# A change to a kernel

A Trainium2 kernel in raw Bass. Each change is traced through the code before it is run; then its result is given, and at the end why.

## The inputs

From the reference program:

~~~python
D_MODEL = 1024
BATCH = 1
SEQ = 1024
DEPTH = 1
DEC_BATCH = 1
DEC_SEQ = 32
PAST_LEN = 1024
CHUNK = 64
HA = 8
DKA = 128
DVA = 128
CONV_W = 4
QK_A = HA * DKA
VA = HA * DVA
C_CONV = 2 * QK_A + VA
HB = 8
DHB = 64
WB = HB * DHB
BAND_CHUNKS = 8
BAND_PAST = BAND_CHUNKS * CHUNK
REL_MIN = -(CHUNK - 1)
REL_MAX = 128
N_REL = REL_MAX - REL_MIN + 1
O_Z = C_CONV
O_B = O_Z + VA
O_A = O_B + HA
O_QKV_B = O_A + HA
O_GATE = O_QKV_B + 3 * WB
N_IN = O_GATE + 2 * D_MODEL
N_GROUPS = 4
EXP_PER_GROUP = 4
N_EXPERTS = N_GROUPS * EXP_PER_GROUP
D_EXPERT = 256
TOP_K = 2
ALPHA = (2 * DEPTH) ** 0.25
BETA_INIT = (8 * DEPTH) ** -0.25
LN_EPS = 1e-5
RMS_EPS = 1e-6
kernel_name = 'hybrid_streaming_encoder_step'
~~~

The reference program's inputs, by name, type and shape:

~~~text
x_prompt: float32 [1, 1024, 1024]
x_sample: float32 [1, 32, 1024]
c_prompt: float32 [1, 1024]
c_sample: float32 [1, 1024]
state_conv_a: float32 [1, 1, 3, 3072]
state_gdn: float32 [1, 1, 8, 128, 128]
cache_k_b: float32 [1, 1, 512, 8, 64]
cache_v_b: float32 [1, 1, 512, 8, 64]
ln_in_g: float32 [1024]
ln_in_b: float32 [1024]
w_mod: float32 [1, 1024, 6144]
b_mod: float32 [1, 6144]
w_in: float32 [1, 1024, 7696]
conv_w: float32 [1, 4, 3072]
a_log: float32 [1, 8]
dt_bias: float32 [1, 8]
gdn_norm_w: float32 [1, 128]
rel_bias: float32 [1, 8, 192]
w_up_a: float32 [1, 1024, 1024]
w_up_b: float32 [1, 512, 1024]
w_out: float32 [1, 1024, 1024]
ln1_g: float32 [1, 1024]
ln1_b: float32 [1, 1024]
w_rg: float32 [1, 1024, 4]
b_rg: float32 [1, 4]
w_re: float32 [1, 1024, 16]
b_re: float32 [1, 16]
w_gate_e: float32 [1, 16, 1024, 256]
w_up_e: float32 [1, 16, 1024, 256]
w_down_e: float32 [1, 16, 256, 1024]
ln2_g: float32 [1, 1024]
ln2_b: float32 [1, 1024]
~~~

## The kernel

This version passes the check below. Parts that the changes do not touch are left out, as marked.

~~~python
from contextlib import ExitStack
import numpy as np
import concourse.bass as bass
from concourse import mybir
F32 = mybir.dt.float32
F32R = mybir.dt.float32r
ALU = mybir.AluOpType
ACT = mybir.ActivationFunctionType
AX = mybir.AxisListType
P = 128
D = 1024
KD = D // P
PR = 1024
SR = 32
ROWS = PR + SR
TILES = PR // P + 1
PAD = TILES * P
NJ = 3
NW = ROWS // NJ
PIN = PR - 2 * NW
HA = 8
CH = 64
# ... lines 23 to 25 left out
CONVW = RAW - (CW - 1)
SCONV = PR + CW - 1
HB = 8
DHB = 64
# ... lines 30 to 36 left out
ROW_SECTIONS = (2, 4, 3, 5)
MAXCH = 32
TCH = MAXCH + 4
RING = 4
# ... lines 41 to 46 left out
C_ID, C_CUM, C_ONE, C_NEG, C_M16, C_MOFF, C_CH0, C_CH1, C_BLK, C_VAL, C_SUM, C_IOTA = range(12)
# ... lines 48 to 50 left out
def rows_of(t):
    return P if t < TILES - 1 else SR
class Chain:
    def __init__(self, eng, sem, base=0):
        self.eng, self.sem, self.base, self.n = eng, sem, base, 0
    def mark(self, ins):
        ins.then_inc(self.sem, 1)
        self.n += 1
    def wait(self, n=None):
        self.eng.wait_ge(self.sem, self.base + (self.n if n is None else n))
    def link(self, ins):
        self.mark(ins)
# ... lines 63 to 65 left out
class Core:
    def __init__(self, nc, ctx, dram):
        self.nc, self.ctx, self.d = nc, ctx, dram
        self.used = []
    def h(self, k, lo, hi):
        return [m[:, k, lo:hi] for m in self.hT]
    def ones(self):
        return self.consts[:, C_ONE, :].unsqueeze(1).to_broadcast([P, KD, P])
    def sem(self, name):
        s = self.nc.alloc_semaphore(name=name)
        self.used.append(s)
        return s
# ... lines 78 to 87 left out
            self.nc.release_semaphore(s)
def sb(nc, ctx, name, shape, dtype=F32):
    return ctx.enter_context(nc.sbuf_tensor(name, shape, dtype))
def plain(ap):
    return ap.bitcast(F32)
def split_matmul(pe, out, lhsT, rhs, start, stop):
    (lh, ll), (rh, rl) = lhsT, rhs
    pe.matmul(out, lh, rh, start=start, stop=False)
    pe.matmul(out, lh, rl, start=False, stop=False)
    return pe.matmul(out, ll, rh, start=False, stop=stop)
def ln_stats(st, x, rows, stats, mv):
    half = D // 2
    for i in range(2):
        st.mark(st.eng.bn_stats(stats[0:rows, i * 6:i * 6 + 6], x[0:rows, i * half:(i + 1) * half]))
    st.wait()
# ... lines 103 to 126 stand in the diff
        x = [sb(nc, ctx, f"x{i}", [P, D]) for i in range(NX)]
        lng = sb(nc, ctx, "lng", [P, D])
        lnb = sb(nc, ctx, "lnb", [P, D])
        wba = sb(nc, ctx, "wba", [P, KD, BA])
        wba2 = [sb(nc, ctx, f"wba_{n}", [P, KD, BA], F32R) for n in ("high", "low")]
        baT = sb(nc, ctx, "baT", [BA, ROWS])
        stats = sb(nc, ctx, "stats", [P, 12])
        mv = sb(nc, ctx, "mv", [P, TILES, 2])
        std = sb(nc, ctx, "std", [P, TILES])
        rstd = sb(nc, ctx, "rstd", [P, TILES])
        ba = sb(nc, ctx, "ba", [P, TILES, BA])
        y = sb(nc, ctx, "y", [P, 4, TILES, HA])
        gv = sb(nc, ctx, "gv", [P, TILES, HA])
        eps = sb(nc, ctx, "eps", [P, 1])
        psm = [ctx.enter_context(nc.psum_tensor(f"psm{i}", [P, 512], F32)) for i in range(2)]
        ps = [ctx.enter_context(nc.psum_tensor(f"psx{i}", [P, KD, P], F32)) for i in range(2)]
        psb = ctx.enter_context(nc.psum_tensor("psba", [P, 512], F32))
# ... lines 144 to 152 stand in the diff
            c.sem("n_" + n) for n in ("chain", "eps", "baT", "sigin", "sig", "g", "cum", "ein", "e", "acts"))
# ... lines 154 to 182 stand in the diff
                    if 1 <= t and t - 1 + NX < TILES:
# ... lines 184 to 201 stand in the diff
                    if t < TILES:
                        act.wait_ge(stat_done, t + 1)
                        act.activation(std[0:rows_of(t), t:t + 1], mv[0:rows_of(t), t, 1:2], ACT.Sqrt,
                                       bias=eps[0:rows_of(t), :]).then_inc(std_done, 1)
                    u = t - NX + 1
                    if 0 <= u < TILES:
                        s = 0 if u < TILES - 1 else 1
                        act.wait_ge(cols, 1)
                        act.wait_ge(xT, u + 1)
                        if u >= 2:
                            act.wait_ge(hT_done, u - 1)
                        for k in range(KD):
                            a = act.activation(hx[u % 2][:, k, 0:rows_of(u)], ps[u % 2][:, k, 0:rows_of(u)],
                                               ACT.Identity, bias=modc[:, 0 * KD + k, s:s + 1],
                                               scale=modc[:, 1 * KD + k, s:s + 1])
                        a.then_inc(hx_done, 1)
                act.wait_ge(sig_in, 1)
                act.activation(y[:, 0, :, :], ba[:, :, 0:HA], ACT.Sigmoid).then_inc(sig, 1)
                act.activation(y[:, 2, :, :], y[:, 2, :, :], ACT.Exp, scale=-1.0).then_inc(acts, 1)
                act.wait_ge(acts, 1)
                act.activation(y[:, 2, :, :], y[:, 2, :, :], ACT.Ln, bias=c.one[:, :]).then_inc(sig, 1)
                act.wait_ge(e_in, 1)
                act.activation(y[:, 0, :, :], y[:, 0, :, :], ACT.Exp).then_inc(e_done, 1)
                act.activation(y[:, 1, :, :], y[:, 1, :, :], ACT.Exp).then_inc(e_done, 1)
                for r in range(2):
                    act.activation(y[:, 2 + r, :, :],
                                   psg[:, (2 + r) * TILES * HA:(3 + r) * TILES * HA].rearrange("p (t h) -> p t h", h=HA),
# ... lines 229 to 235 stand in the diff
                    pool.tensor_tensor(xt[0:r, :], xt[0:r, :], lng[0:r, :], ALU.mult).then_inc(xg, 1)
                    pool.wait_ge(xg, t + 1)
                    pool.tensor_tensor(xt[0:r, :], xt[0:r, :], lnb[0:r, :], ALU.add).then_inc(x0_done, 1)
# ... lines 239 to 281 stand in the diff
                                      c.consts[0:BA, C_ID, 0:BA])
                tr.then_inc(ba_T, 1)
                pe.wait_ge(g_ready, 1)
                for i, m in enumerate((C_CUM, C_BLK, C_CH0, C_CH1)):
                    mm = pe.matmul(psg[:, i * TILES * HA:(i + 1) * TILES * HA], c.consts[:, m, :],
                                   gv[:, :, :].rearrange("p t h -> p (t h)"), start=True, stop=True)
                mm.then_inc(cum_ready, 1)
            @block.vector
            def _(dve):
                st = Chain(dve, dchain)
                st.mark(dve.memset(c.one[:, :], 1.0))
                st.mark(dve.memset(ba[:, :, :], 0.0))
                dve.memset(eps[:, :], LN_EPS).then_inc(eps_set, 1)
                def norm(t):
                    r, xt = rows_of(t), x[t % NX]
                    dve.wait_ge(x_in[t % NX], 16 * (t // NX + 1))
                    ln_stats(st, xt, r, stats, mv[:, t, :])
                    dve.tensor_copy(rstd[0:r, t:t + 1], mv[0:r, t, 0:1]).then_inc(stat_done, 1)
                    dve.wait_ge(std_done, t + 1)
                    dve.wait_ge(stat_done, t + 1)
# ... lines 302 to 340 stand in the diff
                dve.wait_ge(ba_T, 1)
                st.mark(dve.tensor_copy(ba[:, 0:TILES - 1, :],
                                        psb[:, 0:(TILES - 1) * BA].rearrange("p (t c) -> p t c", c=BA)))
                st.link(dve.tensor_copy(ba[0:SR, TILES - 1, :], psb[0:SR, (TILES - 1) * BA:TILES * BA]))
                st.link(dve.tensor_tensor(y[:, 1, :, :], ba[:, :, HA:2 * HA],
                                          c.adt[:, 1, :].unsqueeze(1).to_broadcast([P, TILES, HA]), ALU.add))
                st.link(dve.tensor_scalar(y[:, 3, :, :], y[:, 1, :, :], 0.0, None, ALU.max))
                dve.scalar_tensor_tensor(out=flat2(y[:, 2, :, :]), in0=flat2(y[:, 3, :, :]), scalar=2.0,
                                         in1=flat2(y[:, 1, :, :]), op0=ALU.mult, op1=ALU.subtract).then_inc(sig_in, 1)
                dve.wait_ge(sig, 2)
                st.wait()
                valid = c.consts[:, C_VAL, 0:TILES].unsqueeze(2).to_broadcast([P, TILES, HA])
                tok = [c.tok[:, :, q, :].rearrange("p h t -> p t h") for q in range(NQ)]
                st.mark(dve.tensor_tensor(tok[Q_BETA], y[:, 0, :, :], valid, ALU.mult))
                st.link(dve.tensor_tensor(y[:, 1, :, :], y[:, 2, :, :], y[:, 3, :, :], ALU.add))
                st.link(dve.tensor_tensor(y[:, 1, :, :], y[:, 1, :, :],
                                          c.adt[:, 0, :].unsqueeze(1).to_broadcast([P, TILES, HA]), ALU.mult))
# ... lines 358 to 363 left out
                pg = [psg[:, i * n:(i + 1) * n].rearrange("p (t h) -> p t h", h=HA) for i in range(2)]
# ... lines 365 to 372 left out
def phase_deltanet(nc, c):
# ... lines 374 to 379 left out
    with ExitStack() as ctx:
# ... lines 381 to 404 left out
        bank = [ctx.enter_context(nc.psum_tensor(f"bk{i}", [P, 512], F32)) for i in range(8)]
        pj, stg, aux, obank = bank[0:2], bank[2:5], bank[5:8], (bank[7], bank[2])
        s = {n: c.sem("g_" + n) for n in (
# ... lines 408 to 423 left out
        with nc.Block() as block:
# ... lines 425 to 471 left out
            def _(act):
                def take(hh, n):
                    b, j = n // NJ, n % NJ
                    act.wait_ge(s["pj_ready"], JOBS * hh + n + 1)
                    if j == 0 and not isinstance(hh, int) or j == 0 and hh > 0:
                        if b < 3:
                            act.wait_ge(s["raw_used"], 3 * (hh - 1) + b + 1)
                        else:
                            act.wait_ge(s["z_used"], hh)
                    src = pj[n % 2]
                    if b == 3:
                        a = act.activation(rawz[:, j * NW:(j + 1) * NW], src[:, 0:NW], ACT.Copy)
                    elif j < 2:
                        a = act.activation(raw[b][:, CW - 1 + j * NW:CW - 1 + (j + 1) * NW], src[:, 0:NW], ACT.Copy)
                    else:
                        act.activation(raw[b][:, SOFF:SOFF + SR], src[:, PIN:NW], ACT.Copy)
                        a = act.activation(raw[b][:, CW - 1 + 2 * NW:CW - 1 + PR], src[:, 0:PIN], ACT.Copy)
                    a.then_inc(s["pj_taken"], 1)
                def head(h, last):
# ... lines 491 to 493 left out
                    for b in range(3):
# ... lines 495 to 498 left out
                        if not last:
                            take(h + 1, 2 * b)
                            take(h + 1, 2 * b + 1)
                    for b in range(2):
                        if b == 1:
                            act.wait_ge(s["qn"], 2 * h + 1)
                        for j in range(NJ):
                            act.wait_ge(s["ss"], 2 * NJ * h + b * NJ + j + 1)
                            act.activation(rinv[:, j * NW:(j + 1) * NW], aux[j][:, 0:NW], ACT.Ln,
# ... lines 508 to 517 left out
                    if not last:
                        for n in range(6, 9):
                            take(h + 1, n)
# ... lines 521 to 525 left out
                    for t in range(TILES):
                        r = rows_of(t)
                        act.wait_ge(s["o"], TILES * h + t + 1)
                        act.activation(obuf[0:r, t, :], obank[t % 2][0:r, 0:P], ACT.Copy).then_inc(s["o_taken"], 1)
                        if not last and t in (4, 7):
                            take(h + 1, 9 if t == 4 else 10)
# ... lines 532 to 536 left out
                    if not last:
                        take(h + 1, 11)
                act.wait_ge(s["init"], 1)
                for n in range(JOBS):
                    take(0, n)
# ... lines 542 to 546 left out
            def _(pool):
                def split(h, b):
                    pool.wait_ge(s["w_raw"], 16 * (4 * h + b) + 16)
                    if not isinstance(h, int) or h > 0:
                        pool.wait_ge(s["pj_ready"], JOBS * (h - 1) + NJ * (b + 1))
                    hi, lo = (m[:, :, :] for m in w2[b])
                    raw_w = wraw[:, :, :]
                    pool.tensor_tensor(hi, raw_w, c.ones(), ALU.mult).then_inc(s["w_high"], 1)
                    pool.wait_ge(s["w_high"], 4 * h + b + 1)
                    pool.tensor_tensor(lo, raw_w, plain(hi), ALU.subtract).then_inc(s["w_split"], 1)
                def head(h, splits):
                    for b in (2, 3):
                        if splits >= 2:
                            split(h + 1, b)
                    pool.wait_ge(s["hq"], h + 1)
                    pool.tensor_tensor(Q[:, :].rearrange("p (t n) -> p t n", n=P),
                                       c.consts[:, C_ONE, :].unsqueeze(1).to_broadcast([P, TILES, P]),
# ... lines 564 to 566 left out
                    pool.tensor_tensor(zs[:, :], zs[:, :], nw[:, 0:1].to_broadcast([P, ROWS]), ALU.mult).then_inc(s["zn"], 1)
# ... lines 568 to 580 left out
                    for dst, src, stage in ((Q, A0T, T_A), (A1T, A0T, BT)):
                        for g in range(NGRP):
                            pool.wait_ge(s["st_dve"], st_base(h) + NGRP * stage + g + 1)
                            pool.tensor_tensor(grp3(dst, g), grp3(src, g), eye, ALU.add).then_inc(s["st_pool"], 1)
# ... lines 585 to 592 left out
            def _(pe):
                def product(hh, n):
# ... lines 595 to 598 left out
                    for k in range(KD):
                        mm = split_matmul(pe, pj[n % 2][:, 0:NW], [m[:, k, :] for m in w2[b]],
                                          c.h(k, j * NW, (j + 1) * NW), start=(k == 0), stop=(k == KD - 1))
                        if k == KD - 1:
                            mm.then_inc(s["pj_ready"], 1)
# ... lines 604 to 607 left out
                def head(h, last):
# ... lines 609 to 612 left out
                    def stage(n, mms):
                        for g in range(NGRP):
                            pe.wait_ge(s["st_dve"], st_base(h) + NGRP * (n - 1) + g + 1)
                            for t in range(G3 * g, G3 * g + G3):
                                mm = mms(t, stg[g][:, (t - G3 * g) * P:(t - G3 * g + 1) * P])
                            mm.then_inc(s["st_ready"], 1)
# ... lines 619 to 622 left out
                    def turn(m):
                        return lambda t, out: pe.transpose(out, tl(m, t), c.consts[:, C_ID, :])
# ... lines 625 to 662 left out
                    for i in range(2 * NGRP):
# ... lines 664 to 667 left out
                        for t in range(G3 * g, G3 * g + G3):
                            lhsT, rhs = ((kb, A0T), (A0T, bv))[i % 2]
                            mm = pe.matmul(aux[i % 2][:, (t - G3 * g) * P:(t - G3 * g + 1) * P],
                                           tl(lhsT, t), tl(rhs, t), start=True, stop=True)
                        mm.then_inc(s["wk_ready"], 1)
# ... lines 673 to 676 left out
                    for n in range(NCHUNK):
                        t, r = n // 2, n % 2
                        lo, hi = r * CH, r * CH + CH
# ... lines 680 to 699 left out
                        mm = pe.matmul(obank[t % 2][lo:hi, 0:P], PT[lo:hi, t * P + lo:t * P + hi],
                                       u[lo:hi, t % 2, :], start=False, stop=True)
                        if r == 1 or n == NCHUNK - 1:
                            mm.then_inc(s["o"], 1)
# ... lines 704 to 714 left out
            def _(dve):
                PER = 14
                def head(h):
# ... lines 718 to 723 left out
                    for b in range(3):
# ... lines 725 to 729 left out
                        for k in range(1, CW):
                            ins = dve.scalar_tensor_tensor(out=cvb, in0=raw[b][:, k:k + CONVW],
# ... lines 732 to 735 left out
                            else:
                                ins.then_inc(s["conv"], 1)
# ... lines 738 to 746 left out
                    def take(n, op):
                        for g in range(NGRP):
                            ready(n, g)
                            op(g).then_inc(s["st_dve"], 1)
                    def copy(m):
                        return lambda g: dve.tensor_copy(grp(m, g), stg[g][:, 0:W3])
                    def add(m):
# ... lines 754 to 760 left out
                    def decay(g):
                        dve.wait_ge(s["st_act"], 2 * NGRP * h + g + 1)
                        for t, ps in tiles(g):
                            ins = dve.scalar_tensor_tensor(out=Dm[:, t * P:(t + 1) * P], in0=ps,
# ... lines 765 to 770 left out
                    def split(g):
                        for t, ps in tiles(g):
                            for m, mask in ((A0, C_M16), (nN, C_MOFF)):
                                ins = dve.scalar_tensor_tensor(out=m[:, t * P:(t + 1) * P], in0=ps,
                                                               scalar=hq[:, Q_NBETA, t:t + 1], in1=c.consts[:, mask, :],
                                                               op0=ALU.mult, op1=ALU.mult)
                        return ins
# ... lines 778 to 804 left out
                    for n in range(NCHUNK):
                        t, r = n // 2, n % 2
                        lo, hi = r * CH, r * CH + CH
# ... lines 808 to 812 left out
                        dve.scalar_tensor_tensor(out=new, in0=old, scalar=hq[:, Q_GL0 + r, t:t + 1], in1=aux[1][:, 0:P],
                                                 op0=ALU.mult, op1=ALU.add).then_inc(s["S"], 1)
# ... lines 815 to 817 left out
                    dve.tensor_reduce(ssq[:, 0, :], osq, AX.X, ALU.add).then_inc(s["ssq"], 1)
                    dve.wait_ge(s["rms"], h + 1)
                    dve.tensor_tensor(obuf[:, :, :], obuf[:, :, :],
                                      ssq[:, 2, :].unsqueeze(2).to_broadcast([P, TILES, P]), ALU.mult).then_inc(s["on"], 1)
                    dve.wait_ge(s["zn"], h + 1)
                    dve.wait_ge(s["yat_free"], 16 * (h + 1))
                    for g in range(NGRP):
                        ready(T_O, g)
                        lo, hi = g * W3, min((g + 1) * W3, ROWS)
# ... lines 827 to 838 left out
                for i, (sem, n) in enumerate(((s["pj_taken"], 2), (s["st_dve"], NGRP), (s["o_taken"], 2))):
                    dve.memset(ssq[:, 0, i:i + 1], 0.0).then_inc(sem, n)
# ... lines 841 to 843 left out
def phase_attention(nc, c):
# ... lines 845 to 852 left out
    with ExitStack() as ctx:
# ... lines 854 to 871 left out
        sc = [ctx.enter_context(nc.psum_tensor(f"sc{i}", [P, 1024], F32)) for i in range(2)]
        pst = ctx.enter_context(nc.psum_tensor("pst", [P, 1024], F32))
        pso = ctx.enter_context(nc.psum_tensor("pso", [P, 512], F32))
        psy = ctx.enter_context(nc.psum_tensor("psy", [P, 512], F32))
        s = {n: c.sem("a_" + n) for n in (
# ... lines 877 to 886 left out
        with nc.Block() as block:
            @block.sync
            def _(sp):
# ... lines 890 to 909 left out
                def clear(p):
                    n = TCH // PAIRS
                    dst = d["expert_out"].rearrange("(c p) n -> p c n", p=P)[:, bass.ds(n * p, n), :]
                    sp.dma_start(dst, zero[:, :].unsqueeze(1).to_broadcast([P, n, D])).then_inc(s["cleared"], 16)
# ... lines 914 to 980 left out
            def _(pool):
                def split(p, b):
                    pool.wait_ge(s[f"w{b}"], 16 * p + 16)
                    if not isinstance(p, int):
                        pool.wait_ge(s["pj_ready"], JOBS * (p - 1) + NJ * (b + 1))
                    hi, lo = (m[:, :, :] for m in w2[b])
                    pool.tensor_tensor(hi, w[b][:, :, :], c.ones(), ALU.mult).then_inc(s["w_high"], 1)
                    pool.wait_ge(s["w_high"], 3 * p + b + 1)
                    pool.tensor_tensor(lo, w[b][:, :, :], plain(hi), ALU.subtract).then_inc(s["w_split"], 1)
# ... lines 990 to 995 left out
            def _(pe):
                def pair(p):
                    for n in range(JOBS):
# ... lines 999 to 1004 left out
                        if b < 3:
                            for k in range(KD):
                                mm = split_matmul(pe, sc[n % 2][:, 0:NW], [m[:, k, :] for m in w2[b]],
                                                  c.h(k, j * NW, (j + 1) * NW), start=(k == 0), stop=(k == KD - 1))
                        else:
                            for t in range(NJ * j, NJ * j + NJ):
                                r = rows_of(t)
                                mm = pe.transpose(sc[n % 2][0:r, (t - NJ * j) * P:(t - NJ * j + 1) * P],
                                                  vT[:, t * P:t * P + r], c.consts[:, C_ID, :])
                        mm.then_inc(s["pj_ready"], 1)
                    pe.wait_ge(s["pj_taken"], JOBS * (p + 1) + 2)
                    pe.wait_ge(s["cache"], 32 * p + 32)
                    def scores(i):
                        t, e = i // 2, i % 2
                        lo, hi = e * DHB, e * DHB + DHB
# ... lines 1020 to 1028 left out
                        for a, b, rhs in pieces:
                            mm = pe.matmul(sc[i % 2][:, a:b], lhsT, rhs, start=True, stop=True)
                        mm.then_inc(s["sc_ready"], 1)
                    def turn(i):
                        t = i // 2
                        n = keys(t)[1]
                        pe.wait_ge(s["p_ready"], UNITS * p + i + 3)
                        pe.wait_ge(s["pt_taken"], UNITS * p + i + 1)
                        for k in range(n):
                            m = SR if t == TILES - 1 and k == n - 1 else P
                            tr = pe.transpose(pst[0:m, k * P:(k + 1) * P], pr[i % 2][:, k * P:k * P + m],
                                              c.consts[:, C_ID, :])
                        tr.then_inc(s["pt_ready"], 1)
                    def values(i):
# ... lines 1043 to 1047 left out
                        cols = slice(e * DHB, e * DHB + DHB)
                        for k in range(n):
# ... lines 1050 to 1054 left out
                            mm = pe.matmul(pso[:, cols], pt[i % 2][0:m, k * P:(k + 1) * P], rhs,
                                           start=(k == 0), stop=(k == n - 1))
                        mm.then_inc(s["pv_ready"], 1)
                    def turn_out(t):
                        pe.wait_ge(s["o_taken"], TILES * p + t + 2)
                        pe.wait_ge(s["y_taken"], TILES * p + t + 1)
                        pe.transpose(psy[:, 0:P], osb[t % 2][:, :], c.consts[:, C_ID, :]).then_inc(s["oT_ready"], 1)
# ... lines 1062 to 1074 left out
            def _(dve):
# ... lines 1076 to 1080 left out
                for lo, hi, src in ((0, FIRST, tab[:, 0:1].to_broadcast([HB, FIRST])), (FIRST, end, tab[:, :]),
                                    (end, TAB, tab[:, NREL - 1:NREL].to_broadcast([HB, TAB - end]))):
                    dve.tensor_scalar(tab8[:, lo:hi], src, inv, None, ALU.mult).then_inc(s["tab8"], 1)
# ... lines 1084 to 1128 left out
def phase_merge(nc, c):
    d = c.d
    RINGP = 3
    NUP = (HA, PAIRS)
    with ExitStack() as ctx:
# ... lines 1134 to 1139 left out
        ps = [[ctx.enter_context(nc.psum_tensor(f"pm{i}{q}", [P, 512], F32)) for q in range(2)] for i in range(RINGP)]
        wg_in, wu_in = ([c.sem(f"x_{n}{q}") for q in range(2)] for n in ("wg", "wu"))
        y_in = [[c.sem(f"x_y{q}{j}") for j in range(NJ)] for q in range(2)]
        w_high, w_split, g_ready, u_ready, sg_done, taken, chain, init = (c.sem("x_" + n) for n in (
            "whigh", "wsplit", "g", "u", "sg", "taken", "chain", "init"))
        with nc.Block() as block:
            @block.sync
            def _(sp):
# ... lines 1148 to 1159 left out
                for q in range(2):
                    for j in range(NJ):
                        cols = slice(j * NW, (j + 1) * NW)
                        sp.dma_start(y[q][:, :, cols], d[("ya", "yb")[q]].rearrange("h p r -> p h r")[:, :, cols]).then_inc(y_in[q][j], 16)
# ... lines 1164 to 1170 left out
            def _(pool):
                def split(n, q):
                    pool.wait_ge(wg_in[q], 16 * n + 16)
                    if not isinstance(n, int):
                        pool.wait_ge(g_ready, NJ * (2 * n + q - 1))
                    hi, lo = (t[:, :, :] for t in wg2[q])
                    pool.tensor_tensor(hi, wg[q][:, :, :], c.ones(), ALU.mult).then_inc(w_high, 1)
                    pool.wait_ge(w_high, 2 * n + q + 1)
                    pool.tensor_tensor(lo, wg[q][:, :, :], plain(hi), ALU.subtract).then_inc(w_split, 1)
# ... lines 1180 to 1185 left out
            def _(pe):
                pe.wait_ge(init, 1)
                with pe.Fori(0, KD) as n:
                    for q in range(2):
                        pe.wait_ge(w_split, 2 * n + q + 1)
                        for j in range(NJ):
                            job = NJ * q + j
                            gate, up = ps[job % RINGP]
                            pe.wait_ge(taken, 2 * NJ * n + job + 1)
                            for k in range(KD):
                                mm = split_matmul(pe, gate[:, 0:NW], [t[:, k, :] for t in wg2[q]],
                                                  c.h(k, j * NW, (j + 1) * NW), start=(k == 0), stop=(k == KD - 1))
                            mm.then_inc(g_ready, 1)
# ... lines 1199 to 1201 left out
                            for k in range(NUP[q]):
                                mm = pe.matmul(up[:, 0:NW], wu[q][:, k, :], y[q][:, k, j * NW:(j + 1) * NW],
                                               start=(k == 0), stop=(k == NUP[q] - 1))
                            mm.then_inc(u_ready, 1)
            @block.scalar
            def _(act):
                act.wait_ge(init, 1)
                with act.Fori(0, KD) as n:
                    for job in range(2 * NJ):
                        act.wait_ge(g_ready, 2 * NJ * n + job + 1)
                        act.wait_ge(taken, 2 * NJ * n + job + 1)
                        act.activation(sg[job % RINGP][:, :], ps[job % RINGP][0][:, 0:NW], ACT.Sigmoid).then_inc(sg_done, 1)
            @block.vector
            def _(dve):
                PER = NJ
                dve.memset(m[0][:, 0:1], 0.0).then_inc(taken, RINGP)
                dve.memset(m[1][:, 0:1], 0.0).then_inc(init, 1)
                with dve.Fori(0, KD) as n:
                    st = Chain(dve, chain, PER * n)
                    for q in range(2):
                        for j in range(NJ):
# ... lines 1223 to 1226 left out
                            dve.wait_ge(taken, 2 * NJ * n + job + RINGP)
                            if q == 0:
                                dve.tensor_tensor(m[j][:, :], up, g, ALU.mult).then_inc(taken, 1)
                            else:
                                st.link(dve.tensor_tensor(g, up, g, ALU.mult))
                                dve.tensor_tensor(c.mixT[:, bass.ds(n, 1), j * NW:(j + 1) * NW].rearrange("p a r -> p (a r)"),
                                                  m[j][:, :], g, ALU.add).then_inc(taken, 1)
                    assert st.n == PER, st.n
def phase_residual(nc, c):
    d = c.d
    NR = NG + NE
    with ExitStack() as ctx:
# ... lines 1239 to 1252 left out
        psy = [ctx.enter_context(nc.psum_tensor(f"py{i}", [P, 1024], F32)) for i in range(2)]
        pst = ctx.enter_context(nc.psum_tensor("pt_x1", [P, KD, P], F32))
        psr = ctx.enter_context(nc.psum_tensor("p_rt", [P, 512], F32))
        wo_in = [c.sem(f"r_wo{h}") for h in range(2)]
        x_in, x_out, h_out = ([c.sem(f"r_{n}{i}") for i in range(2)] for n in ("xin", "xout", "hout"))
        small, y_ready, var_ready, std_ready, x1_ready, h2_ready, xT, ha, hd, chain, rt, res, init, norm = (
            c.sem("r_" + n) for n in ("small", "y", "var", "std", "x1", "h2", "xT", "ha", "hd", "chain", "rt",
                                      "res", "init", "norm"))
        with nc.Block() as block:
            @block.sync
            def _(sp):
                def x_tile(t):
                    sp.dma_start(x0[t % 2][0:rows_of(t), :], d["x0"][t * P:t * P + rows_of(t), :]).then_inc(x_in[t % 2], 16)
# ... lines 1266 to 1268 left out
                rows = d["gate_rows"].rearrange("(g s k) c -> g s (k c)", g=4, s=2)
                for g in range(3):
                    for st in range(2):
                        sp.dma_start(gt[:, g, st, :], rows[g, st].partition_broadcast(P)).then_inc(small, 16)
                sp.dma_start(lng[:, :], d["ln1_g"].partition_broadcast(P)).then_inc(small, 16)
                sp.dma_start(lnb[:, :], d["ln1_b"].partition_broadcast(P)).then_inc(small, 16)
# ... lines 1275 to 1290 left out
            def _(pe):
                def turn(t):
                    r = rows_of(t)
                    pe.wait_ge(h2_ready, t + 1)
                    if t >= 1:
                        pe.wait_ge(ha, t)
                        pe.wait_ge(hd, t)
                    for k in range(KD):
                        tr = pe.transpose(pst[:, k, 0:r], h2[t % 2][0:r, k * P:(k + 1) * P], c.consts[0:r, C_ID, 0:r])
                    tr.then_inc(xT, 1)
                def route(t):
# ... lines 1302 to 1305 left out
                    for k in range(KD):
                        mm = pe.matmul(psr[0:r, t * NR:(t + 1) * NR], h2T[t % 2][:, k, 0:r], wr[:, k, :],
                                       start=(k == 0), stop=(k == KD - 1))
                    mm.then_inc(rt, 1)
                for t in range(TILES):
# ... lines 1311 to 1313 left out
                    for h in range(2):
                        if t == 0:
                            pe.wait_ge(wo_in[h], 16)
                        for k in range(KD):
                            mm = pe.matmul(psy[t % 2][0:r, h * 512:(h + 1) * 512], c.mixT[:, k, t * P:t * P + r],
# ... lines 1319 to 1396 left out
def phase_dispatch(nc, c):
    d = c.d
    with ExitStack() as ctx:
# ... lines 1400 to 1418 left out
        pso = ctx.enter_context(nc.psum_tensor("ps_rows", [P, 512], F32))
        chain, e_in, e_out, sel_ready, cnt_ready, small, zero_out, slots, scat, rows_in, rows_T, zr = (
# ... lines 1421 to 1546 left out
def phase_experts(nc, c):
    d = c.d
    with ExitStack() as ctx:
# ... lines 1550 to 1555 left out
        psT = ctx.enter_context(nc.psum_tensor("psT", [P, KD, P], F32))
        psU = [ctx.enter_context(nc.psum_tensor(f"psU{i}", [P, 512], F32)) for i in range(2)]
        psA = ctx.enter_context(nc.psum_tensor("psA", [P, 512], F32))
        psD = ctx.enter_context(nc.psum_tensor("psD", [P, 1024], F32))
        g_in, o_out = [c.sem(f"e_g{i}") for i in range(2)], [c.sem(f"e_o{i}") for i in range(2)]
        (idx_ready, xT, xTa, xTd, up, sgd, a, aTt, aTs, dn, oa, od, experts_ready, init, pdone) = (
            c.sem("e_" + n) for n in ("idx", "xT", "xTa", "xTd", "up", "sg", "a", "aT", "aTs", "dn", "oa", "od",
                                      "ready", "init", "pool"))
# ... lines 1564 to 1580 left out
        with nc.Block() as block:
# ... lines 1582 to 1612 left out
            def _(pe):
                pe.wait_ge(init, 1)
                def turn(n, b, k):
                    pe.wait_ge(g_in[b], 16 * k + 16)
                    pe.wait_ge(xTa, n + 1)
                    pe.wait_ge(xTd, n + 1)
                    for i in range(KD):
                        tr = pe.transpose(psT[:, i, :], xg[b][:, i * P:(i + 1) * P], c.consts[:, C_ID, :])
                    tr.then_inc(xT, 1)
                def first(n, b):
# ... lines 1623 to 1628 left out
                    for i in range(KD):
                        mm = pe.matmul(psU[b][:, :], xgT[b][:, i, :], c.wgu[:, bass.ds(place, 1), i, :].rearrange("p a c -> p (a c)"),
                                       start=(i == 0), stop=(i == KD - 1))
                    mm.then_inc(up, 1)
                def turn2(n, b):
                    pe.wait_ge(a, n + 3)
                    pe.wait_ge(aTs, n + 1)
                    for i in range(DE // P):
                        tr = pe.transpose(psA[:, i * P:(i + 1) * P], ab[b][:, i * P:(i + 1) * P], c.consts[:, C_ID, :])
                    tr.then_inc(aTt, 1)
                def second(n, b, k):
# ... lines 1640 to 1643 left out
                    for h in range(2):
                        for i in range(DE // P):
                            mm = pe.matmul(psD[:, h * 512:(h + 1) * 512], aT[b][:, i, :],
# ... lines 1647 to 1655 left out
                def turn(n, b, k):
                    act.wait_ge(xT, n + 3)
                    act.wait_ge(up, n + 1)
                    act.activation(xgT[b][:, 0:KD // 2, :], psT[:, 0:KD // 2, :], ACT.Copy).then_inc(xTa, 1)
# ... lines 1660 to 1684 left out
                def index(n, b):
                    dve.wait_ge(xT, n + 1)
                    dve.tensor_copy(idx[b][:, :], c.rows[:, bass.ds(n, 1)]).then_inc(idx_ready, 1)
# ... lines 1688 to 1690 left out
                def turn(n, b, k):
                    dve.wait_ge(xT, n + 3)
                    dve.wait_ge(up, n + 1)
                    dve.tensor_copy(xgT[b][:, KD // 2:KD, :], psT[:, KD // 2:KD, :]).then_inc(xTd, 1)
                    index(n + 2, b)
# ... lines 1696 to 1706 left out
    NX = 4
# ... lines 1708 to 1717 left out
        small, e_scaled, var_ready, std_ready, norm, gained, y_ready, chain, init, e_used = (c.sem("f_" + n) for n in (
            "small", "escaled", "var", "std", "norm", "gained", "y", "chain", "init", "eused"))
# ... lines 1720 to 1808 left out
    same, blk = r // CH == col // CH, r // 16 == col // 16
# ... lines 1810 to 1826 left out
    w_in = a["w_in"][0]
# ... lines 1828 to 1864 left out
def build(nc, d):
    with ExitStack() as ctx:
        c = Core(nc, ctx, d)
        c.consts = sb(nc, ctx, "consts", [P, NCONST, P])
        c.adt = sb(nc, ctx, "adt", [P, 2, HA])
        c.one = sb(nc, ctx, "one", [P, 1])
        c.lg = sb(nc, ctx, "logits", [P, TILES, NG + NE])
        c.gw = sb(nc, ctx, "expert_weights", [P, 2, TILES])
        c.slots = ctx.enter_context(nc.sbuf_tensor("slots", [P, 2, TILES], mybir.dt.int32))
        c.rows = sb(nc, ctx, "slot_row_cols", [P, TCH])
# ... lines 1875 to 1915 left out
~~~

## The check

Each version is built for the chip and then run in the instruction-level simulator with its race detector on. The run must end, and the outputs must be finite and agree with the reference within bounds. A version can fail by a data race, a semaphore race, a deadlock, NaN or inf, wrong values, a read of memory that it has not written, or a refusal by the build. The simulator fills memory that was never written with NaN and refuses most reads of bytes that still belong to an earlier tile. The race detector takes semaphore waits and drains, with what follows from them, as order. Queue order serves between TensorE's matmuls and transposes, except in the row-tile case below; on another engine it does not order a compute instruction's write after an earlier compute instruction's read, whatever the distance. It also counts as data races, when nothing orders them, two engines on one PSUM bank and 32-partition quadrant, reads included; two matmuls from different row tiles of one tiling mode into one bank and quadrant; and two Pool instructions in which different Q7 cores both read or both write the same 16 partitions, the cores being counted from each operand's start partition. A wait on an engine's compute instruction covers its earlier compute instructions. Most reads of SBUF or PSUM bytes last written under another tensor's name are refused, padding included.

## Change 1, to the kernel above

~~~diff
--- before.py
+++ after.py
@@ -103,24 +103,17 @@
     st.link(st.eng.bn_aggr(mv[0:rows, :], stats[0:rows, :]))
 def phase_entry(nc, c):
     d = c.d
-    NX = NWM = 4
+    NX = 4
     HALF = 512
     NCHK = 6 * D // HALF
-    LEAD = 2 * D // HALF
     BA = 2 * HA
-    jobs = [("mod", n) for n in range(LEAD)]
-    for t in range(TILES):
-        jobs += [("turn", t)]
-        if LEAD + t < NCHK:
-            jobs += [("mod", LEAD + t)]
-        jobs += [("ba", j) for j in range(NJ) if t == min(-(-NW * (j + 1) // P), TILES - 1) and t < TILES - 1]
-    jobs += [("ba", NJ - 1)]
-    taken = [j for j in jobs if j[0] != "turn"]
+    NG3 = NCHK // 4
+    KH = KD // 2
     with ExitStack() as ctx:
-        wm = [sb(nc, ctx, f"wm{i}", [P, KD, HALF]) for i in range(NWM)]
+        wm = [[sb(nc, ctx, f"wm{i}{j}", [P, KH, HALF]) for j in range(4)] for i in range(2)]
         cT = sb(nc, ctx, "cT", [P, KD, 2])
         sc = sb(nc, ctx, "silu_c", [P, KD, 2])
-        mod = sb(nc, ctx, "mod", [2, 6 * D])
+        mod = sb(nc, ctx, "mod", [P, NG3, HALF])
         hx = [sb(nc, ctx, f"hx{i}", [P, KD, P]) for i in range(2)]
         modc = sb(nc, ctx, "mod_cols", [P, 2 * KD, 2])
         al = sb(nc, ctx, "al", [P, 2, HA])
@@ -144,9 +137,9 @@
         psg = ctx.enter_context(nc.psum_tensor("psg", [P, 512], F32))
         x_in = [c.sem(f"n_xin{i}") for i in range(NX)]
         x0_out = [c.sem(f"n_x0out{i}") for i in range(NX)]
-        w_in = [c.sem(f"m_w{i}") for i in range(NWM)]
-        c_in, small, silu_done, nega_done, m_ready, m_taken = (
-            c.sem("n_" + n) for n in ("cin", "small", "silu", "nega", "mready", "mtaken"))
+        w_in = [c.sem(f"m_w{i}") for i in range(2)]
+        c_in, small, silu_done, nega_done, m_ready, m_taken, b_ready, b_taken, bm_in, mod_clear = (
+            c.sem("n_" + n) for n in ("cin", "small", "silu", "nega", "mready", "mtaken", "bready", "btaken", "bmin", "mclear"))
         colsT, cols, rows_out, stat_done, std_done, xn, xg, x0_done, xT, hx_done, hT_done, wba_split = (
             c.sem("n_" + n) for n in ("colsT", "cols", "rowsout", "stat", "std", "xn", "xg", "x0", "xT", "hx", "hT", "wba"))
         dchain, eps_set, ba_T, sig_in, sig, g_ready, cum_ready, e_in, e_done, acts = (
@@ -154,29 +147,38 @@
         with nc.Block() as block:
             @block.sync
             def _(sp):
-                def w_mod(n):
-                    sp.dma_start(wm[n % NWM][:, :, :], d["w_mod"][n]).then_inc(w_in[n % NWM], 16)
+                def w_mod(m, h):
+                    if m > 0:
+                        sp.wait_ge(m_ready, 2 * m + h - 1)
+                    for j in range(4):
+                        sp.dma_start(wm[h][j][:, :, :], d["w_mod"][4 * m + j][:, KH * h:KH * h + KH, :]).then_inc(w_in[h], 16)
                 def x_tile(t):
                     sp.dma_start(x[t % NX][0:rows_of(t), :], d["x"][t * P:t * P + rows_of(t), :]).then_inc(x_in[t % NX], 16)
                 sp.dma_start(cT[:, :, :], d["cT"]).then_inc(c_in, 16)
-                w_mod(0)
                 x_tile(0)
-                sp.dma_start(mod[:, :], d["b_mod"].partition_broadcast(2)).then_inc(small, 16)
+                w_mod(0, 0)
                 sp.dma_start(al[:, :, :], d["a_dt"].unsqueeze(0).to_broadcast([P, 2, HA])).then_inc(small, 16)
                 sp.dma_start(lng[:, :], d["ln_in_g"].partition_broadcast(P)).then_inc(small, 16)
                 sp.dma_start(lnb[:, :], d["ln_in_b"].partition_broadcast(P)).then_inc(small, 16)
-                w_mod(1)
                 sp.dma_start(c.consts[:, :, :], d["consts"]).then_inc(small, 16)
                 sp.dma_start(wba[:, :, :], d["w_ba"]).then_inc(small, 16)
+                sp.wait_ge(mod_clear, 1)
+                rows = d["b_mod"].rearrange("(m j c) -> j m c", m=NG3, j=4)
+                for j in range(4):
+                    sp.dma_start(mod[32 * j:32 * j + 2, :, :], rows[j].unsqueeze(0).to_broadcast([2, NG3, HALF])).then_inc(bm_in, 16)
                 x_tile(1)
-                w_mod(2)
+                w_mod(0, 1)
                 x_tile(2)
-                w_mod(3)
                 x_tile(3)
                 for t in range(TILES):
-                    if t + NWM < NCHK:
-                        sp.wait_ge(m_ready, taken.index(("mod", t)) + 1)
-                        w_mod(t + NWM)
+                    if t == 0:
+                        w_mod(1, 0)
+                    if t == 1:
+                        w_mod(1, 1)
+                    if t == 4:
+                        w_mod(2, 0)
+                    if t == 7:
+                        w_mod(2, 1)
                     sp.wait_ge(x0_done, t + 1)
                     sp.dma_start(d["x0"][t * P:t * P + rows_of(t), :],
                                  x[t % NX][0:rows_of(t), :]).then_inc(x0_out[t % NX], 16)
@@ -184,18 +186,22 @@
                         sp.wait_ge(x0_out[(t - 1) % NX], 16 * ((t - 1) // NX + 1))
                         sp.wait_ge(xT, t)
                         x_tile(t - 1 + NX)
-                sp.wait_ge(m_taken, taken.index(("mod", NCHK - 1)) + 1)
                 out = d["gate_rows"].rearrange("(g s k) c -> g s (k c)", g=4, s=2)
-                for g, sec in enumerate(ROW_SECTIONS):
-                    sp.dma_start(out[g], mod[:, sec * D:(sec + 1) * D]).then_inc(rows_out, 16)
-                sp.wait_ge(rows_out, 64)
+                for m in range(1, NG3):
+                    sp.wait_ge(m_taken, 4 * m + 4)
+                    for g, sec in enumerate(ROW_SECTIONS):
+                        for n in (2 * sec, 2 * sec + 1):
+                            if n // 4 == m:
+                                lo = n % 4 * 32
+                                sp.dma_start(out[g][:, n % 2 * HALF:n % 2 * HALF + HALF], mod[lo:lo + 2, m, :]).then_inc(rows_out, 16)
+                sp.wait_ge(rows_out, 128)
                 for i, q in enumerate(x0_out):
                     sp.wait_ge(q, 16 * len(range(i, TILES, NX)))
             @block.scalar
             def _(act):
                 act.wait_ge(c_in, 16)
                 act.activation(sc[:, :, :], cT[:, :, :], ACT.Silu).then_inc(silu_done, 1)
-                act.wait_ge(small, 96)
+                act.wait_ge(small, 80)
                 act.activation(c.adt[:, 0, :], al[:, 0, :], ACT.Exp).then_inc(nega_done, 1)
                 act.wait_ge(eps_set, 1)
                 for t in range(TILES + NX):
@@ -229,7 +235,8 @@
                                    ACT.Exp).then_inc(e_done, 1)
             @block.gpsimd
             def _(pool):
-                pool.wait_ge(small, 96)
+                pool.memset(mod[:, 0, :], 0.0).then_inc(mod_clear, 1)
+                pool.wait_ge(small, 80)
                 for t in range(TILES):
                     r, xt = rows_of(t), x[t % NX]
                     pool.wait_ge(xn, t + 1)
@@ -239,43 +246,56 @@
             @block.tensor
             def _(pe):
                 pe.wait_ge(silu_done, 1)
-                done = 0
-                for kind, n in jobs:
-                    if kind == "turn":
-                        if n == 0:
-                            pe.wait_ge(small, 96)
-                            pe.wait_ge(m_taken, LEAD)
-                            for i in range(2 * KD):
-                                tr = pe.transpose(psb[:, 2 * i:2 * i + 2], mod[0:2, i * P:(i + 1) * P],
-                                                  c.consts[0:2, C_ID, 0:2])
-                            tr.then_inc(colsT, 1)
-                        rows = rows_of(n)
-                        pe.wait_ge(x0_done, n + 1)
-                        if n >= 2:
-                            pe.wait_ge(hx_done, n - 1)
-                        for k in range(KD):
-                            tr = pe.transpose(ps[n % 2][:, k, 0:rows], x[n % NX][0:rows, k * P:(k + 1) * P],
-                                              c.consts[0:rows, C_ID, 0:rows])
-                        tr.then_inc(xT, 1)
-                        continue
-                    out = psm[done % 2]
-                    if done >= 2:
-                        pe.wait_ge(m_taken, done - 1)
-                    if kind == "mod":
-                        pe.wait_ge(w_in[n % NWM], 16 * (n // NWM + 1))
-                        for k in range(KD):
-                            mm = pe.matmul(out[0:2, :], sc[:, k, :], wm[n % NWM][:, k, :],
-                                           start=(k == 0), stop=(k == KD - 1))
-                        mm.then_inc(m_ready, 1)
-                    else:
-                        pe.wait_ge(hT_done, min(-(-NW * (n + 1) // P), TILES))
-                        pe.wait_ge(wba_split, 2)
-                        for k in range(KD):
-                            mm = split_matmul(pe, out[0:BA, 0:NW], [m[:, k, :] for m in wba2],
-                                              c.h(k, n * NW, (n + 1) * NW), start=(k == 0), stop=(k == KD - 1))
-                        mm.then_inc(m_ready, 1)
-                    done += 1
-                pe.wait_ge(m_taken, done)
+                def mods(m, h):
+                    pe.wait_ge(w_in[h], 64 * (m + 1))
+                    if m >= 2 and h == 0:
+                        pe.wait_ge(m_taken, 4 * (m - 1))
+                    for k in range(KH):
+                        for j in range(4):
+                            mm = pe.matmul(psm[m % 2][32 * j:32 * j + 2, :], sc[:, KH * h + k, :], wm[h][j][:, k, :],
+                                           start=(h == 0 and k == 0), stop=(h == 1 and k == KH - 1))
+                    mm.then_inc(m_ready, 1)
+                def columns():
+                    pe.wait_ge(small, 80)
+                    pe.wait_ge(m_taken, 4)
+                    for i in range(4):
+                        tr = pe.transpose(psb[:, i * P:(i + 1) * P], mod[:, 0, i * P:(i + 1) * P], c.consts[:, C_ID, :])
+                    tr.then_inc(colsT, 1)
+                def turn(n):
+                    rows = rows_of(n)
+                    pe.wait_ge(x0_done, n + 1)
+                    if n >= 2:
+                        pe.wait_ge(hx_done, n - 1)
+                    for k in range(KD):
+                        tr = pe.transpose(ps[n % 2][:, k, 0:rows], x[n % NX][0:rows, k * P:(k + 1) * P],
+                                          c.consts[0:rows, C_ID, 0:rows])
+                    tr.then_inc(xT, 1)
+                def project(n):
+                    pe.wait_ge(hT_done, min(-(-NW * (n + 1) // P), TILES))
+                    pe.wait_ge(wba_split, 2)
+                    if n > 0:
+                        pe.wait_ge(b_taken, n)
+                    for k in range(KD):
+                        mm = split_matmul(pe, psg[0:BA, 0:NW], [m[:, k, :] for m in wba2],
+                                          c.h(k, n * NW, (n + 1) * NW), start=(k == 0), stop=(k == KD - 1))
+                    mm.then_inc(b_ready, 1)
+                mods(0, 0)
+                mods(0, 1)
+                columns()
+                for t in range(TILES):
+                    turn(t)
+                    if t == 3:
+                        mods(1, 0)
+                    if t == 5:
+                        project(0)
+                    if t == 6:
+                        mods(1, 1)
+                    if t == 7:
+                        project(1)
+                mods(2, 0)
+                project(2)
+                mods(2, 1)
+                pe.wait_ge(b_taken, NJ)
                 for t in range(TILES):
                     rows = rows_of(t)
                     tr = pe.transpose(psb[0:rows, t * BA:(t + 1) * BA], baT[0:BA, t * P:t * P + rows],
@@ -302,39 +322,49 @@
                     st.link(dve.reciprocal(rstd[0:r, t:t + 1], std[0:r, t:t + 1]))
                     dve.tensor_scalar(xt[0:r, :], xt[0:r, :], mv[0:r, t, 0:1], rstd[0:r, t:t + 1],
                                       ALU.subtract, ALU.mult).then_inc(xn, 1)
-                def take(m, kind, n):
-                    dve.wait_ge(m_ready, m + 1)
-                    src = psm[m % 2]
-                    if kind == "mod":
-                        lo, one = n * HALF, 1.0 if n * HALF // D in (1, 2, 4, 5) else 0.0
-                        ins = dve.scalar_tensor_tensor(out=mod[0:2, lo:lo + HALF], in0=src[0:2, :], scalar=one,
-                                                       in1=mod[0:2, lo:lo + HALF], op0=ALU.add, op1=ALU.add)
-                        ins.then_inc(m_taken, 1)
-                        if n == LEAD - 1:
-                            dve.wait_ge(colsT, 1)
-                            dve.tensor_copy(modc[:, :, :], psb[:, 0:4 * KD].rearrange("p (i s) -> p i s", s=2)).then_inc(cols, 1)
-                    else:
-                        dve.tensor_copy(baT[0:BA, n * NW:(n + 1) * NW], src[0:BA, 0:NW]).then_inc(m_taken, 1)
+                def mods(m):
+                    if m == 0:
+                        dve.wait_ge(bm_in, 64)
+                    dve.wait_ge(m_ready, 2 * m + 2)
+                    for j in range(4):
+                        lo, n = 32 * j, 4 * m + j
+                        one = 1.0 if n * HALF // D in (1, 2, 4, 5) else 0.0
+                        dve.scalar_tensor_tensor(out=mod[lo:lo + 2, m, :], in0=psm[m % 2][lo:lo + 2, :], scalar=one,
+                                                 in1=mod[lo:lo + 2, m, :], op0=ALU.add, op1=ALU.add).then_inc(m_taken, 1)
+                    if m == 0:
+                        dve.wait_ge(colsT, 1)
+                        dve.tensor_copy(modc[:, :, :].rearrange("p (j i) s -> p j i s", j=4),
+                                        psb[:, :].rearrange("p (i j q) -> p j i q", i=4, j=4)[:, :, :, 0:2]).then_inc(cols, 1)
+                def project(n):
+                    dve.wait_ge(b_ready, n + 1)
+                    dve.tensor_copy(baT[0:BA, n * NW:(n + 1) * NW], psg[0:BA, 0:NW]).then_inc(b_taken, 1)
                 def split(t):
                     r = rows_of(t)
                     dve.wait_ge(hx_done, t + 1)
                     hi, lo = (m[:, :, t * P:t * P + r] for m in c.hT)
                     st.link(dve.tensor_copy(hi, hx[t % 2][:, :, 0:r]))
                     dve.tensor_tensor(lo, hx[t % 2][:, :, 0:r], plain(hi), ALU.subtract).then_inc(hT_done, 1)
-                for i, (kind, n) in enumerate(taken):
-                    if kind == "mod" and n < TILES:
-                        norm(n)
-                    if i == 0:
-                        dve.wait_ge(small, 96)
+                for t in range(NX):
+                    norm(t)
+                    if t == 0:
+                        dve.wait_ge(small, 80)
                         dve.tensor_copy(wba2[0][:, :, :], wba[:, :, :]).then_inc(wba_split, 1)
                         dve.wait_ge(wba_split, 1)
                         dve.tensor_tensor(wba2[1][:, :, :], wba[:, :, :], plain(wba2[0][:, :, :]),
                                           ALU.subtract).then_inc(wba_split, 1)
-                    if kind == "ba" and n == NJ - 1:
-                        split(TILES - 1)
-                    take(i, kind, n)
-                    if kind == "mod" and n >= LEAD:
-                        split(n - LEAD)
+                mods(0)
+                for t in range(TILES):
+                    split(t)
+                    if t + NX < TILES:
+                        norm(t + NX)
+                    if t == 5:
+                        project(0)
+                    if t == 6:
+                        mods(1)
+                    if t == 7:
+                        project(1)
+                project(2)
+                mods(2)
                 dve.wait_ge(nega_done, 1)
                 st.mark(dve.tensor_scalar(c.adt[:, 0, :], c.adt[:, 0, :], -1.0, None, ALU.mult))
                 st.mark(dve.tensor_copy(c.adt[:, 1, :], al[:, 1, :]))
~~~

### Trace

1. Hunks.
- H1: `NWM`, `LEAD`, `jobs` and `taken` go. NG3=3, KH=4. `wm` becomes 2×4 tiles [128,4,512]. `mod` becomes [128,3,512].
- H2: `w_in` has 2 semaphores. New: `b_ready`, `b_taken`, `bm_in`, `mod_clear`.
- H3 (SP): `w_mod(m,h)` issues four DMAs on `w_in[h]`. `b_mod` goes in four DMAs on `bm_in`. The x0 loop gets new weight loads.
- H4 (SP, ACT): eight gate-row DMAs, `rows_out` 128, ACT waits `small` 80.
- H5 (Pool): memset of `mod[:,0,:]`, `small` 80.
- H6 (PE): `mods` into `psm[m%2]` quadrants, `columns` into `psb`, `project` into `psg`, new order.
- H7 (DVE): `mods`, `project`, new order.

2. Counts. `small` has five DMAs left (al, lng, lnb, consts, wba), so 80 is the full count. `bm_in` is 4×16=64. Sections 2,4,3,5 give n=4,5,8,9,6,7,10,11: eight DMAs, 128. `wm` stays 8×8 KiB = 64 KiB, and `mod` shrinks from 24 KiB to 6 KiB per partition.

3. Can early increments meet `w_in[h]`? PE waits 64(m+1). `w_mod(m,h)` for m>0 waits `m_ready` ≥ 2m+h−1: (1,0)→1, (1,1)→2, (2,0)→3, (2,1)→4. `m_ready` counts mods (0,0),(0,1),(1,0),(1,1),(2,0),(2,1) as 1..6. So each refill follows the last matmul that read `wm[h]`, and that matmul came after the previous full wait. The Trainium skill, "TensorE: Matmul & The Clock Gate", states that matmuls complete in program order, so one increment covers all sixteen. No fifth DMA is in flight at any wait.

4. `mod` writers. The Pool memset covers `[:,0,:]`. SP waits `mod_clear` before the bias DMAs into partitions 32j..32j+1 for all three m. `rows[j]` with "(m j c)" gives chunk 4m+j, which matches `n = 4*m+j`. DVE waits `bm_in` 64 before `mods(0)`, and `mods(1)` and `mods(2)` sit behind that wait. `columns` reads all 128 partitions of slice 0 after `m_taken` 4. That wait chains back through `bm_in` and `mod_clear` to the memset. Slices 1 and 2 are read only on written partitions.

5. PSUM accumulation in `psm`. Four groups share one bank, in quadrants 0..3. The Trainium skill, "PSUM — Partial Sum Buffer", says a first matmul clears bits only in the quadrants it writes, and that column tiles may share a bank. All four matmuls use K=128 from partition 0, so they form one row tile. Output starts 0, 32, 64 and 96 are among the listed tile positions. `start` is set at (h=0,k=0) for each j.
Reuse: `psm[0]` for m=2 waits `m_taken` 4. `psm[1]` is first used at m=1. DVE reads after `m_ready` 2m+2, when PE has left that bank. The DVE operands have one PSUM input and one SBUF input, both starting at `lo`.

6. `modc` layout. `psb[p, i*128+q'] = mod[q',0,i*128+p]` with q'=32j+s. The view "(i j q)" with q=32 gives `modc[p,4j+i,s]` = column 512j+128i+p, which is 128·(4j+i)+p, as before. Both patterns have three free dims, and the bank is fully written.
Later PE transposes into `psb` come after `hT_done` waits, which cover the earlier DVE copy.

7. `psg` sharing. `project(n)` on PE waits `b_taken` n. The cumulative matmuls follow `pe.wait_ge(b_taken, NJ)`, and they use `start=True`. Thresholds on `hT_done`: ceil(352/128)=3, ceil(704/128)=6, min(9,9)=9. DVE reads `psg[0:16,0:352]`, exactly what was written.

8. Deadlock trace. Line 183 is `1 <= t and t-1+NX < TILES`, so SP loads x tile t+3 at t=1..5 after `xT` ≥ t. NX=4 is unchanged, and ACT's order is sqrt(t), then hx(t−3), with `hT_done` ≥ u−1.
- Start: SP waits only `mod_clear` and issues x0..x3, (0,0) and (0,1). DVE runs norm 0..3. ACT runs sqrt 0..3 before hx(0) needs `cols`. PE runs mods(0,·). DVE `mods(0)` gives `m_taken` 4, then `columns`, then `cols`.
- SP t=0: (1,0) needs 1; x0 out. t=1: (1,1) needs 2; `xT` 1 from turn(0); load x4.
- ACT hx(0). DVE split(0), then norm(4) with x4 and sqrt(4). ACT hx(1) needs turn(1). SP t=2 loads x5 after `xT` 2. DVE split(1), norm(5). PE turn(2) needs `hx_done` 1. SP t=3 needs x0_done 4 and `xT` 3, then loads x6. ACT sqrt(5), hx(2). DVE split(2), norm(6). ACT sqrt(6). turn(3) needs hx 2, then hx(3).
- PE mods(1,0) needs `w_in[0]` 128, issued at t=0, so `m_ready`=3. SP t=4: (2,0), x0_done 5, `xT` 4, load x7. DVE split(3), norm(7). turn(4) needs hx 3. SP t=5 needs `xT` 5, then loads x8. ACT sqrt(7), hx(4). DVE split(4), norm(8). ACT sqrt(8), hx(5) after turn(5).
- PE project(0) needs `hT_done` 3, which is met. DVE split(5), project(0). turn(6), then mods(1,1) gives `m_ready` 4. DVE split(6), mods(1). turn(7) needs hx 6. project(1) needs `hT_done` 6 and `b_taken` 1. SP t=7 issues (2,1) at 4.
- turn(8) needs hx 7 (u=6). mods(2,0) needs 192, issued at t=4. ACT hx(8) needs `hT_done` 7. DVE split(7), project(1), split(8). PE project(2) needs 9 and `b_taken` 2. mods(2,1) gives 6. DVE project(2), mods(2).
Every wait is met, so no cycle forms.

9. Removed waits. `pe.wait_ge(m_taken, done)` protected the `baT` reads and is replaced by `b_taken` 3.
The old SP wait is replaced by `m_taken` 8 and 12. At m=1, SP reads `mod[·,1,:]` while DVE may write `mod[·,2,:]`; these are disjoint bytes. n=4..7 map to m=1 and `lo`=n%4·32, which agrees with the writer.

10. Same-engine neighbours on DVE. norm 0..3 now run back to back and share `stats`. Does bn_stats(t+1) overwrite it before bn_aggr(t) has read it? `st.link(bn_aggr)` marks; the rest of `link` is in lines 63–65, left out. Independently of that, `dve.wait_ge(stat_done, t+1)` waits on the later copy, which covers bn_aggr.
The write of `rstd` by reciprocal comes after the same wait. The four `mods` ops touch disjoint partitions, and each op has only one SBUF tensor input.
`hx` reuse is guarded by `hT_done` u−1, and x slot reuse by `xT` and `x0_out`, both unchanged. The Pool memset and the first Pool `tensor_tensor` touch different tensors.

11. Intermediate waits on single-engine counters (`m_ready`, `m_taken`, `b_ready`, `b_taken`) each have one incrementing engine, so the thresholds are unambiguous.

12. Weighing. No race, stall or index error follows from the printed lines. The riskiest new access is the four-quadrant accumulation in `psm`, including the output at partition 96. Its flags are per quadrant, its reads are closed by `dve.wait_ge(m_ready, 2*m+2)`, and its reuse by `pe.wait_ge(m_taken, 4*(m-1))`. The next riskiest is the full-partition transpose of `mod`, closed by the memset and `mod_clear`. The forecast is a pass; the residual risk is a build refusal of the partition-offset matmul.

Verdict before the run: it passes the check (chance of passing: 77 in 100).

### Result

The version passed the check. It also gave the right result on a Trainium2 chip.

## Why change 1 passed

A near version failed with a data race:

~~~text
PsumBankConflict: PSUM bank conflict (core 0): PE WRITE(psba) and the earlier PE WRITE(psba) both use PSUM bank 6, partitions 0-31, and nothing orders them: the earlier instruction is PE instruction #36 and engine PE is only synchronized with PE instructions through #32. PSUM collision: two Tensor Engine matmuls from different row tiles (stationary operands at SBUF partitions 0 and 32, tiling mode 32x128) write the same PSUM bank quadrant (partitions 0-127 and 0-127) without ordering. The PE array runs different row tiles of one tiling mode concurrently; on trn2 this is NRT error 1004 (PSUM_COLLISION) at 4 or more fp32 columns per matmul and silently wrong sums at 1-2 columns.
[cut]
~~~

From that version to this one (the hunks that bear on the fault; one other is left out):

~~~diff
--- before.py
+++ after.py
@@ -163,4 +163,5 @@
                 sp.dma_start(c.consts[:, :, :], d["consts"]).then_inc(small, 16)
                 sp.dma_start(wba[:, :, :], d["w_ba"]).then_inc(small, 16)
+                sp.wait_ge(mod_clear, 1)
                 rows = d["b_mod"].rearrange("(m j c) -> j m c", m=NG3, j=4)
                 for j in range(4):
@@ -235,4 +236,5 @@
             @block.gpsimd
             def _(pool):
+                pool.memset(mod[:, 0, :], 0.0).then_inc(mod_clear, 1)
                 pool.wait_ge(small, 80)
                 for t in range(TILES):
@@ -257,8 +259,6 @@
                     pe.wait_ge(small, 80)
                     pe.wait_ge(m_taken, 4)
-                    for i in range(2 * KD):
-                        lo = i // 4 * 32
-                        tr = pe.transpose(psb[:, 2 * i:2 * i + 2], mod[lo:lo + 2, 0, i % 4 * P:(i % 4 + 1) * P],
-                                          c.consts[lo:lo + 2, C_ID, lo:lo + 2])
+                    for i in range(4):
+                        tr = pe.transpose(psb[:, i * P:(i + 1) * P], mod[:, 0, i * P:(i + 1) * P], c.consts[:, C_ID, :])
                     tr.then_inc(colsT, 1)
                 def turn(n):
@@ -334,5 +334,6 @@
                     if m == 0:
                         dve.wait_ge(colsT, 1)
-                        dve.tensor_copy(modc[:, :, :], psb[:, 0:4 * KD].rearrange("p (i s) -> p i s", s=2)).then_inc(cols, 1)
+                        dve.tensor_copy(modc[:, :, :].rearrange("p (j i) s -> p j i s", j=4),
+                                        psb[:, :].rearrange("p (i j q) -> p j i q", i=4, j=4)[:, :, :, 0:2]).then_inc(cols, 1)
                 def project(n):
                     dve.wait_ge(b_ready, n + 1)
~~~

The exposed place is `columns()`. `mod[:, 0, :]` now holds its rows in pairs that start at partitions 0, 32, 64 and 96, and all of them must reach one bank, `psb`.

The near version ran 16 transposes of `mod[lo:lo + 2, ...]` with `lo = i // 4 * 32`. Each `lo` is another row tile, and only queue order stood between them. The message names "stationary operands at SBUF partitions 0 and 32". After the 32 matmuls of `mods(0, 0)` and `mods(0, 1)`, #36 is likely i=3 and the colliding write i=4.

The rule comes from the message, and the Trainium skill, "PSUM — Partial Sum Buffer", agrees: different row tiles of one tiling mode may not write one bank quadrant unordered. At 2 columns each, the chip would likely err silently (not run). The earlier kernel was safe because every transpose read `mod[0:2, ...]`, one row tile.

The line that holds is `pe.transpose(psb[:, i * P:(i + 1) * P], mod[:, 0, i * P:(i + 1) * P], c.consts[:, C_ID, :])`: four transposes over all 128 partitions, one row tile. This reads 120 partitions that no DMA fills. `pool.memset(mod[:, 0, :], 0.0)` writes them, and `sp.wait_ge(mod_clear, 1)` orders the bias DMAs behind it (omitting these: not run). The `[:, :, :, 0:2]` view then picks the 32 wanted columns.

The trace in hindsight. Steps 4, 6 and 8 carried the pass: the memset chain, the `modc` index 128·(4j+i)+p, and the wait-by-wait run all recount correctly.

The trace has one gap. Step 5 tested row tiles only for `psm`. For `columns`, steps 4 and 12 closed the transpose on "the memset and `mod_clear`" alone and never asked about row tiles into `psb`, the hazard that broke the near version.

Step 10 met the left-out body of `link` and closed on the printed `stat_done` wait. The result settles step 12's doubt: the build accepts the partition-offset matmul outputs, 96 included, and the chip run gave the right result.

To carry over. When a change spreads a matmul or transpose operand over SBUF partitions 0, 32, 64 and 96, list the operand's start partition for every TensorE write into each PSUM bank, since different row tiles of one tiling mode into one bank quadrant need a wait or an explicit drain. If one full-partition transpose is used instead, check who writes the filler partitions before it reads them.
